# A change to a kernel

A Trainium2 kernel in raw Bass. Each change is traced through the code before it is run; then its result is given, and at the end why.

## The inputs

From the reference program:

~~~python
D_MODEL = 1024
BATCH = 1
SEQ = 256
DEPTH = 2
HEAD_DIM = 64
FOX_HEADS = 8
SB_HEADS = 8
DIFF_HEADS = 4
DIFF_VDIM = 2 * HEAD_DIM
FOX_WIDTH = FOX_HEADS * HEAD_DIM
SB_WIDTH = SB_HEADS * HEAD_DIM
DIFF_QK_WIDTH = DIFF_HEADS * 2 * HEAD_DIM
DIFF_V_WIDTH = DIFF_HEADS * DIFF_VDIM
BRANCH_WIDTH = 512
N_BRANCHES = 3
Q_BLOCK = 128
FFN_DIM = 3584
N_EXPERTS = 8
TOP_K = 2
RMS_EPS = 1e-6
ALIBI_MAX_BIAS = 8.0
N_DENSE = (DEPTH + 1) // 2
N_MOE = DEPTH // 2
SPLIT_SIZES = (FOX_WIDTH, FOX_WIDTH, FOX_WIDTH, FOX_HEADS,
               SB_WIDTH, SB_WIDTH, SB_WIDTH,
               DIFF_QK_WIDTH, DIFF_QK_WIDTH, DIFF_V_WIDTH,
               N_BRANCHES * D_MODEL)
IN_DIM = sum(SPLIT_SIZES)
kernel_name = 'hybrid_fox_stickbreak_diffattn_moe_block'
_drawn_inputs = setup_inputs
def setup_inputs(seed: int = 0) -> dict:
    key = jax.random.key(seed)
    ks = jax.random.split(key, 20)
    f32 = jnp.float32
    def nrm(k, shape, s):
        return jax.random.normal(k, shape, f32) * s
    return {
        'x': nrm(ks[0], (BATCH, SEQ, D_MODEL), 1.0),
        'c': nrm(ks[1], (BATCH, D_MODEL), 1.0),
        'w_ada': nrm(ks[2], (DEPTH, 2, D_MODEL, 3 * D_MODEL), D_MODEL ** -0.5),
        'b_ada': nrm(ks[3], (DEPTH, 2, 3 * D_MODEL), 0.01),
        'norm_g': 1.0 + nrm(ks[4], (DEPTH, 4, D_MODEL), 0.02),
        'w_in': nrm(ks[5], (DEPTH, D_MODEL, IN_DIM), D_MODEL ** -0.5),
        'fox_f_bias': 2.0 + nrm(ks[6], (DEPTH, FOX_HEADS), 0.5),
        'diff_lambda': nrm(ks[7], (DEPTH, 4, HEAD_DIM), 0.1),
        'diff_subln_g': 1.0 + nrm(ks[8], (DEPTH, DIFF_VDIM), 0.02),
        'w_branch': nrm(ks[9], (DEPTH, N_BRANCHES, BRANCH_WIDTH, D_MODEL), BRANCH_WIDTH ** -0.5),
        'w_out': nrm(ks[10], (DEPTH, D_MODEL, D_MODEL), D_MODEL ** -0.5),
        'ffn_w_gate': nrm(ks[11], (N_DENSE, D_MODEL, FFN_DIM), D_MODEL ** -0.5),
        'ffn_w_up': nrm(ks[12], (N_DENSE, D_MODEL, FFN_DIM), D_MODEL ** -0.5),
        'ffn_w_down': nrm(ks[13], (N_DENSE, FFN_DIM, D_MODEL), FFN_DIM ** -0.5),
        'moe_router': nrm(ks[14], (N_MOE, D_MODEL, N_EXPERTS), D_MODEL ** -0.5),
        'moe_w_gate': nrm(ks[15], (N_MOE, N_EXPERTS, D_MODEL, FFN_DIM), D_MODEL ** -0.5),
        'moe_w_up': nrm(ks[16], (N_MOE, N_EXPERTS, D_MODEL, FFN_DIM), D_MODEL ** -0.5),
        'moe_w_down': nrm(ks[17], (N_MOE, N_EXPERTS, FFN_DIM, D_MODEL), FFN_DIM ** -0.5),
    }
def setup_inputs(seed=0):
    import zlib
    import numpy as np
    out = dict(_drawn_inputs(seed))
    spreads = {}
    factors = {}
    for name, (base, spread) in spreads.items():
        noise = np.random.default_rng([zlib.crc32(name.encode()), seed]).standard_normal(out[name].shape)
        drawn = base * np.exp(spread * noise) if base else spread * noise
        out[name] = __import__('jax').numpy.asarray(drawn.astype(out[name].dtype))
    for name, factor in factors.items():
        out[name] = (out[name] * factor).astype(out[name].dtype)
    return out
~~~

## The kernel

This version passes the check below. Parts that the changes do not touch are left out, as marked.

~~~python
import math
from contextlib import ExitStack
import concourse.bass as bass
from concourse import mybir
F32 = mybir.dt.float32
F32R = mybir.dt.float32r
I32 = mybir.dt.int32
ACT = mybir.ActivationFunctionType
ALU = mybir.AluOpType
AX = mybir.AxisListType
P = 128
D = 1024
SEQ = 256
TILES = SEQ // P
KC = D // P
HEAD = 64
NE = 8
FFN = 3584
NB = 512
UC = 2
FB = FFN // NB
HALF = D // NB
FOX, SB, DIFF = range(3)
EPS = 1e-6
MASKED = -float(2 ** 100)
FAR = -1e38
RAW = 6
SPLIT = 4
AHEAD = SPLIT - 1
ADA = 2
ALIGN = 64
LINE = 512
FED_TO_PE = ("h", "hT_hi", "hT_lo", "w_hi", "w_lo", "ada_sum", "ident", "ident_r", "ones", "values_in", "qkT",
# ... lines 34 to 36 left out
MIX_UNITS = 80
STEP_UNITS = 12
PASS_UNITS = STEP_UNITS * FB
MAX_OVER = 3
WIDE = 1024
UNIT = UC * WIDE
MOE_RAW = 6
FT = 4
MOE_ORDER = [("g", 0), ("u", 0), ("g", 1), ("u", 1), ("d", 0), ("g", 2), ("u", 2), ("d", 1), ("g", 3), ("u", 3),
             ("d", 2), ("d", 3)]
MOE_AT = {key: 4 * i for i, key in enumerate(MOE_ORDER)}
MOE_UNITS = 4 * len(MOE_ORDER)
MOE_SIZE = [UNIT // 2 if f == FT - 1 else UNIT for _, f in MOE_ORDER for _ in range(4)]
W_OFF = {}
# ... lines 51 to 55 left out
JOBS = [(kind, n, 0) for n in range(3) for kind in "qkv"]
# ... lines 57 to 60 left out
UNITS = []
# ... lines 62 to 68 left out
JOB_END = {u[0]: i for i, u in enumerate(UNITS)}
HEADS = [(FOX, h) for h in range(8)] + [(SB, h) for h in range(8)] + [(DIFF, h) for h in range(4)]
PAIR_AT = [13, 16, 19, 22] + [26, 29, 32, 35]
SCORE_AT = [at + half for at in PAIR_AT for half in range(2)] + [39, 42, 45, 48]
# ... lines 73 to 77 left out
    for pair, at in enumerate(PAIR_AT):
        ev.append((at, "pair", 2 * pair))
    for k, at in enumerate(SCORE_AT):
# ... lines 81 to 84 left out
    for at, what in zip((5, 6, 8, 9, 17, 18, 21, 24, 28, 29, 34, 37),
                        [(n, qk, t) for n in range(3) for qk in range(2) for t in range(2)]):
# ... lines 87 to 97 left out
GATE_AT = MIX_UNITS - 4
EVENTS = mixer_events()
T_USES = [e[1:] for e in EVENTS if e[1] in ("ff", "cum", "cumT", "qkT", "probsT", "oT")]
T_AT = {key: i for i, key in enumerate(T_USES)}
NT = len(T_USES)
NH = len(HEADS)
ADA_MIX = {0: [(0, 2), (1, 0), (1, 1), (1, 2)], 1: [(2, 2), (3, 0), (3, 1), (3, 2)]}
MIX_PIECES = 4 * KC
FFN_PIECES = 2 * KC
PIECE_AT = [2 + 2 * i for i in range(MIX_PIECES)]
PIECE_LEAD = AHEAD + 2
def region(s, part):
    return part if part < 2 else 2 + s % 2
def build(nc, x, c, w_ada, b_ada, norm_g, w_in, fox_f_bias, diff_lambda, diff_subln_g, w_branch,
# ... lines 112 to 114 left out
    with ctx:
        def sb(name, shape, dt=F32, into=ctx):
            line = LINE if name in FED_TO_PE else ALIGN
            gap = -(-(-nc.sbuf_base // 32) * 32) % line
            if gap:
                into.enter_context(nc.sbuf_tensor(f"before_{name}", [P, gap // 4], F32))
            return into.enter_context(nc.sbuf_tensor(name, shape, dt))
        def sem(name):
            return ctx.enter_context(nc.semaphore(name))
# ... lines 124 to 135 left out
        w_hi = sb("w_hi", [P, SPLIT, UC, NB], F32R)
        w_lo = sb("w_lo", [P, SPLIT, UC, NB], F32R)
# ... lines 138 to 154 left out
        zero_r = sb("zero_r", [P, NB], F32R)
# ... lines 156 to 226 left out
        slot_rows = nc.dram_tensor("slot_rows", [(NE + MAX_OVER + 1) * P, D], F32, kind="Internal").ap()
        out_rows = nc.dram_tensor("out_rows", [(NE + MAX_OVER) * P, D], F32, kind="Internal").ap()
        BLANK = [(slot_rows, b) for b in range(NE + MAX_OVER + 1)] + [(out_rows, NE + j) for j in range(MAX_OVER)]
        ps = ctx.enter_context(nc.psum_tensor("ps", [P, 8, NB], F32))
# ... lines 231 to 234 left out
        hi_ready, lo_ready, unit_used = sem("hi_ready"), sem("lo_ready"), sem("unit_used")
# ... lines 236 to 242 left out
        sums_bcast, gate_ready, shift_ready, scale_ready = (
            sem("sums_bcast"), sem("gate_ready"), sem("shift_ready"), sem("scale_ready"))
        y_squared, y_scaled, y_summed = sem("y_squared"), sem("y_scaled"), sem("y_summed")
        rstd_ready, x_ready, h_ready = sem("rstd_ready"), sem("x_ready"), sem("h_ready")
# ... lines 247 to 274 left out
            def __init__(self, eng, s):
                self.eng, self.s, self.n = eng, s, 0
            def __call__(self, ins):
                self.n += 1
                ins.then_inc(self.s, 1)
                self.eng.wait_ge(self.s, self.n)
        MIX_AT = [0, MIX_UNITS + PASS_UNITS]
        FFN_AT = [MIX_UNITS, 2 * MIX_UNITS + PASS_UNITS]
        PIECE0 = [0, MIX_PIECES, MIX_PIECES + FFN_PIECES]
        BIAS0 = [2, 6, 8]
        GATE_PIECES = [KC, MIX_PIECES, MIX_PIECES + FFN_PIECES + KC]
        MOD_PIECES = [0, 3 * KC, MIX_PIECES + FFN_PIECES, MIX_PIECES + FFN_PIECES + 3 * KC]
        def place(u):
            const, step = u
            return step * STEP_UNITS + const
        def raw_slot(u):
            return u[0] % RAW, raw[:, u[0] % RAW]
        def landings(u):
            const, step = u
            return step * (16 * STEP_UNITS // RAW) + 16 * (const // RAW + 1)
# ... lines 295 to 297 left out
        def moe_place(i, pas):
            return pas * MOE_UNITS + (FFN_AT[1] + i)
        def moe_raw(i):
            s = i % MOE_RAW
            return (raw_wide[:, s] if s < MOE_RAW // 2 else raw_more[:, s - MOE_RAW // 2])[:, 0:MOE_SIZE[i]]
        def moe_landings(i, pas):
            return pas * (16 * MOE_UNITS // MOE_RAW) + 16 * (i // MOE_RAW + 1)
        def moe_w(i):
            s = i % SPLIT
            pair = (hi_wide[:, s], lo_wide[:, s]) if s < SPLIT // 2 else (
                w_hi_more[:, s - SPLIT // 2], w_lo_more[:, s - SPLIT // 2])
            return [w[:, 0:MOE_SIZE[i]] for w in pair]
        def moe_steps(f, pas):
            return pas * FT + (FB + f)
        def chunks(w):
            return w.rearrange("(c p) n -> p c n", p=P)
        def unit_source(layer, i):
            j, c0, _, _ = UNITS[i]
            kind, n, col = JOBS[j]
            if kind == "br":
                w, at = w_branch[layer, n], NB * col
            elif kind == "out":
                w, at = w_out[layer], NB * col
            elif kind == "gl":
                w, at = w_in[layer], W_OFF["gl"] + n * D + NB * col
            else:
                w, at = w_in[layer], W_OFF[f"{kind}{n}"]
            return chunks(w)[:, c0:c0 + UC, at:at + NB]
        def pair(j):
            return (j % 2) * 2 if j < len(JOBS) - 2 else 2 * JOBS[j][2]
        def half_rows(tile, n0=0):
            return tile.rearrange("p (a n) -> p a n", a=HALF)
        def y_block(s, i, t):
            c = i if s % 2 else 1 - i
            return ps[:, 2 * c + t], slice(c * NB, (c + 1) * NB)
        def gate_bank(s):
            return [6, 4, 6, 2][s]
        def y_units(s, i):
            return [MIX_UNITS, MIX_AT[1], FFN_AT[1]][s] - (2 if i == 0 else 0)
        def by_chunk(tile):
            return tile.rearrange("p (a c) k -> p a (c k)", a=HALF)
        def by_tile(hT, c0=0, nc_=KC):
            return hT[:, c0:c0 + nc_, :].rearrange("p c (t k) -> p t c k", t=TILES)
        def ada_rows(s):
            return w_ada[s // 2, s % 2].rearrange("(p k) n -> k p n", k=KC)
        def rows_of_g(layer, k):
            return norm_g[layer, k:k + 1, :].partition_broadcast(P)
        def job_reads(layer, j):
            return 15 * layer + (j + 1 if j < 9 else 9 + (j - 7) // 2)
        def merges(layer, j):
            return 6 * layer + (j - 8) // 2
        block = ctx.enter_context(nc.Block())
        @block.sync
        def _(sp):
            def load_unit(u, src):
                s, slot = raw_slot(u)
                if not (isinstance(u[1], int) and place(u) < RAW):
                    sp.wait_ge(lo_ready, place(u) - RAW + 1)
                sp.dma_start(slot, src).then_inc(raw_landed[s], 16)
            def load_piece(p, s, part, c0):
                if not (isinstance(p[1], int) and p[0] + p[1] < ADA):
                    sp.wait_ge(ada_used, p[1] + (p[0] - ADA + 1))
                w = ada_rows(s)
                row = w[c0] if isinstance(c0, int) else w[bass.ds(c0, 1)].rearrange("o p n -> p (o n)")
                sp.dma_start(ada_piece[:, p[0] % ADA], row[:, part * D:(part + 1) * D]
                             ).then_inc(ada_landed[p[0] % ADA], 16)
            def load_bias(k, s, part):
                if k:
                    sp.wait_ge(bias_used, k)
                sp.dma_start(ada_bias[0:1, :], b_ada[s // 2, s % 2:s % 2 + 1, part * D:(part + 1) * D]
                             ).then_inc(bias_landed, 16)
            def load_g(s):
                sp.wait_ge(scale_ready, s + 1)
                if s < 3:
                    sp.dma_start(g_pre[:], rows_of_g((s + 1) // 2, 2 * ((s + 1) % 2))).then_inc(gpre_landed, 16)
                if s:
                    sp.wait_ge(gate_ready, s)
                sp.dma_start(g_post[:], rows_of_g(s // 2, 2 * (s % 2) + 1)).then_inc(gpost_landed, 16)
            def mixer(layer):
                p = 0
                for i in range(MIX_UNITS):
                    if i == RAW:
                        if layer:
                            sp.wait_ge(y_squared, 8)
                        else:
                            sp.wait_ge(start_used, 2 * KC)
                        sp.dma_start(wff[:], chunks(w_in[layer])[:, :, W_OFF["ff"]:W_OFF["ff"] + 8]
                                     ).then_inc(small_landed, 16)
                        sp.dma_start(f_bias[:], fox_f_bias[layer:layer + 1, :].partition_broadcast(P)
                                     ).then_inc(small_landed, 16)
                        sp.dma_start(dl[:], diff_lambda[layer:layer + 1].partition_broadcast(P)
                                     ).then_inc(small_landed, 16)
                        sp.dma_start(subln[:], diff_subln_g[layer:layer + 1, :].partition_broadcast(P)
                                     ).then_inc(small_landed, 16)
                    if i == RAW + 4:
                        load_g(2 * layer)
                    while p < MIX_PIECES and PIECE_AT[p] + PIECE_LEAD <= i:
                        s, part = ADA_MIX[layer][p // KC]
                        if p % KC == 0:
                            load_bias(BIAS0[2 * layer] + p // KC, s, part)
                        load_piece((PIECE0[2 * layer] + p, 0), s, part, p % KC)
                        p += 1
                    load_unit((MIX_AT[layer] + i, 0), unit_source(layer, i))
                    if layer == 0 and i % 5 == 4 and i // 5 < len(BLANK):
                        rows, b = BLANK[i // 5]
                        sp.dma_start(rows[b * P:(b + 1) * P].rearrange("p (a n) -> p a n", a=HALF),
                                     zero_r[:].bitcast(F32).unsqueeze(1).to_broadcast([P, HALF, NB])
                                     ).then_inc(rows_zeroed, 16)
            def ffn(u0, w_gate, w_up, w_down):
                def wide(at, step, w, cols):
                    for k in range(4):
                        load_unit((u0 + at + k, step), chunks(w)[:, UC * k:UC * (k + 1), cols])
                def down(at, step, f):
                    rows = w_down.rearrange("(f r) n -> f r n", r=NB)
                    rows = rows[f] if isinstance(f, int) else rows[bass.ds(f, 1)].rearrange("o r n -> (o r) n")
                    for k in range(4):
                        load_unit((u0 + at + k, step), chunks(rows)[
                            :, UC * (k % 2):UC * (k % 2 + 1), NB * (k // 2):NB * (k // 2 + 1)])
                wide(0, 0, w_gate, slice(0, NB))
                wide(4, 0, w_up, slice(0, NB))
                load_g(1)
                for part in range(2):
                    load_bias(BIAS0[1] + part, 2, part)
                    load_piece((PIECE0[1] + part, 0), 2, part, 0)
                with sp.Fori(1, FB) as f:
                    wide(8, f - 1, w_gate, bass.ds(f * NB, NB))
                    for part in range(2):
                        load_piece((PIECE0[1] + 2 + part, (f - 1) * 2), 2, part, f)
                    wide(12, f - 1, w_up, bass.ds(f * NB, NB))
                    down(16, f - 1, f - 1)
                for part in range(2):
                    load_piece((PIECE0[1] + 14 + part, 0), 2, part, KC - 1)
                down(PASS_UNITS - 4, 0, FB - 1)
            def expert(w, e):
                return w[0, e] if isinstance(e, int) else w[0][bass.ds(e, 1)].rearrange("o k n -> (o k) n")
            def block_of(rows, b):
                rows = rows.rearrange("(b p) n -> b p n", p=P)
                return rows[b] if isinstance(b, int) else rows[bass.ds(b, 1)].rearrange("o p n -> (o p) n")
            def moe_source(i, e):
                (kind, f), k = MOE_ORDER[i // 4], i % 4
                width = MOE_SIZE[i] // UC
                if kind == "d":
                    rows = MOE_SIZE[i] // WIDE * P
                    at = f * WIDE + k * rows
                    return chunks(expert(moe_w_down, e)[at:at + rows])
                w = expert(moe_w_gate if kind == "g" else moe_w_up, e)
                return chunks(w)[:, UC * k:UC * (k + 1), f * WIDE:f * WIDE + width]
            def moe(pas, e, begun=0):
                first = isinstance(pas, int) and pas == 0
                for i in range(begun, MOE_UNITS):
                    if first and i < MOE_RAW:
                        sp.wait_ge(lo_ready, FFN_AT[1])
                    else:
                        sp.wait_ge(lo_ready, moe_place(i, pas) - MOE_RAW + 1)
                    src = moe_source(i, e)
                    sp.dma_start(moe_raw(i).rearrange("p (c n) -> p c n", n=src.shape[2]), src
                                 ).then_inc(moe_landed[i % MOE_RAW], 16)
                    if i == 12 and not first:
                        sp.wait_ge(out_copied, pas)
                        sp.wait_ge(rows_zeroed, 16 * len(BLANK))
                        sp.dma_start(block_of(out_rows, pas - 1), e_out[:]).then_inc(out_stored, 16)
                    if i == 25:
                        if not first:
                            sp.wait_ge(xT_filled, pas + 2)
                        sp.wait_ge(rows_spread, 64)
                        sp.dma_start(xrow[:], block_of(slot_rows, pas + 1)).then_inc(xrow_landed, 16)
                    if i == 38:
                        if not first:
                            sp.wait_ge(out_stored, pas * 16)
                        sp.sem_inc(out_free, 1)
# ... lines 468 to 479 left out
            mixer(1)
            sp.wait_ge(lo_ready, FFN_AT[1])
            for i in range(MOE_RAW // 2):
                src = moe_source(i, 0)
# ... lines 484 to 501 left out
            for t in range(TILES):
                sp.wait_ge(x_ready, 7 + t)
                sp.dma_start(out[0, t * P:(t + 1) * P, :], xs[:, t]).then_inc(stored, 16)
            sp.wait_ge(stored, 16 * TILES)
        @block.gpsimd
        def _(pool):
# ... lines 508 to 551 left out
            own(nc.gpsimd.iota(slots[:], pattern=[[1, P]], base=0, channel_multiplier=0,
                               allow_small_or_imprecise_dtypes=True))
            own(nc.gpsimd.iota(rank[:], pattern=[[0, TILES], [-1, NE]], base=NE, channel_multiplier=0,
                               allow_small_or_imprecise_dtypes=True))
            nc.gpsimd.iota(index[:], pattern=[[1, NE]], base=0, channel_multiplier=0,
                           allow_small_or_imprecise_dtypes=True).then_inc(moeconst_ready, 1)
            def row_at(q, t):
                return bass.IndirectOffsetOnAxis(ap=row_i[:, q, t:t + 1], axis=0)
            pool.wait_ge(rows_zeroed, 16 * len(BLANK))
            pool.wait_ge(row_ready, 1)
            for t in range(TILES):
                for q in range(2):
                    nc.gpsimd.indirect_dma_start(out=slot_rows, out_offset=row_at(q, t), in_=h[:, t], in_offset=None
                                                 ).then_inc(rows_spread, 16)
            pool.wait_ge(out_last, 16)
            for t in range(TILES):
                for q in range(2):
                    nc.gpsimd.indirect_dma_start(out=y_rows[:, q, t], out_offset=None, in_=out_rows,
                                                 in_offset=row_at(q, t)).then_inc(back_landed[t], 16)
        @block.tensor
        def _(pe):
            mm = nc.tensor.matmul
            def unit(u, banks, stationary, c0, opens, closes):
                s = u[0] % SPLIT
                pe.wait_ge(lo_ready, place(u) + 1)
                for t, bank in enumerate(banks):
                    for k in range(UC):
                        hi, lo = stationary(t, c0 + k)
                        mm(bank, hi, w_hi[:, s, k], start=opens and k == 0, stop=False)
                        mm(bank, hi, w_lo[:, s, k], start=False, stop=False)
                        last = mm(bank, lo, w_hi[:, s, k], start=False, stop=closes and k == UC - 1)
                return last.then_inc(unit_used, 1)
            def of(hi, lo):
                return lambda t, c: (hi[:, c, t * P:(t + 1) * P], lo[:, c, t * P:(t + 1) * P])
            def narrow(o, t, w, chunks_=range(KC)):
                for k in chunks_:
                    for part, x in enumerate(of(hT_hi, hT_lo)(t, k)):
                        last = mm(o, x, w[:, k].rearrange("p a n -> p (a n)"), start=k == 0 and part == 0,
                                  stop=k == KC - 1 and part == 1)
                return last
            def bcast_sum(r, bank):
                for c in range(HALF):
                    last = mm(ps[:, bank + c], ones[:], ada_sum[:, r, c * NB:(c + 1) * NB], start=True, stop=True)
                last.then_inc(sums_bcast, 1)
            def gate(s):
                pe.wait_ge(ada_used, GATE_PIECES[s])
                if s in (0, 2):
                    pe.wait_ge(mT_ready, s + 2)
                bcast_sum(region(s, 2), gate_bank(s))
            def modulation(s):
                if s:
                    pe.wait_ge(ada_used, MOD_PIECES[s])
                    pe.wait_ge(gate_ready, s)
                bcast_sum(1, 6)
                bcast_sum(0, 4)
            def turn_rows(s, half):
                if half == 0:
                    pe.wait_ge(shift_ready, s + 1)
                else:
                    pe.wait_ge(scale_ready, s + 1)
                for t in range(TILES):
                    pe.wait_ge(h_ready, 4 * s + 2 * half + t + 1)
                    for k in range(4):
                        last = nc.tensor.transpose(ps[:, 4 + 2 * half + t, k * P:(k + 1) * P],
                                                   h[:, t, (4 * half + k) * P:(4 * half + k + 1) * P], ident[:])
                    last.then_inc(hT_filled, 1)
            def before_first(s, c0):
                if c0 == UC:
                    turn_rows(s, 1)
                if c0 in (0, 4):
                    pe.wait_ge(hT_ready, 2 * s + 1 + c0 // 4)
            def mixer(layer):
                heads0, uses0 = NH * layer, NT * layer
                def take_t(key):
                    if uses0 + T_AT[key]:
                        pe.wait_ge(t_read, uses0 + T_AT[key])
                def event(e):
                    what, key = e[1], e[1:]
                    if what == "ff":
                        take_t(key)
                        pe.wait_ge(wff_ready, layer + 1)
                        for t in range(TILES):
                            last = narrow(psT[:, 16 * t:16 * t + 16], t, wff_split)
                        last.then_inc(t_filled, 1)
                    elif what == "cum":
                        take_t(key)
                        pe.wait_ge(logf_ready, layer + 1)
                        mm(psT[:, 0:8], tri[:], fgate[:, 3, 0], start=True, stop=True)
                        mm(psT[:, 8:16], ones[:], fgate[:, 3, 0], start=True, stop=False)
                        mm(psT[:, 8:16], tri[:], fgate[:, 3, 1], start=False, stop=True).then_inc(t_filled, 1)
                    elif what == "cumT":
                        take_t(key)
# ... lines 644 to 686 left out
                    elif what == "mergedT":
# ... lines 688 to 699 left out
                        last.then_inc(mT_filled, 1)
                def products(n, chunk, banks):
                    for b in (1, 0):
                        keys = (b + 1) * P
                        for half in range(2):
                            rows = slice(half * HEAD, (half + 1) * HEAD)
                            last = mm(banks[half][:, b * P:b * P + keys], qkT[rows, n, 0, chunk, b * P:(b + 1) * P],
                                      qkT[rows, n, 1, chunk, 0:keys], start=False, stop=True, skip_group_check=True)
                    return last
                def pair_scores(k):
# ... lines 710 to 721 left out
                    for half in range(2):
# ... lines 723 to 726 left out
                        mm(diag, ident_r[:], mask_r[:, branch].unsqueeze(1).to_broadcast([P, TILES, P]),
                           start=branch == SB, stop=False, skip_group_check=True)
                    products(branch, hd // 2, banks).then_inc(scores_done, 2)
                def diff_scores(k):
                    hd = HEADS[k][1]
                    if k == 16:
                        pe.wait_ge(loga_ready, 8 * layer + 8)
                        pe.wait_ge(t_read, uses0 + T_AT[("qkT", DIFF, 1, 1)] + 1)
                    else:
                        pe.wait_ge(exp_done, heads0 + k)
                    banks = [ps[:, 4 + m, 0:3 * P] for m in range(2)]
                    for m in range(2):
                        mm(banks[m], slope_r[:, hd], dist_r[:], start=True, stop=False, skip_group_check=True)
                    products(DIFF % 2, hd, banks).then_inc(scores_done, 1)
                def values(k):
                    branch, hd = HEADS[k]
# ... lines 743 to 753 left out
                    for b in range(TILES):
                        o = psO[:, at + b * width:at + (b + 1) * width]
                        for s in range(b + 1):
                            last = mm(o, probsT[:, k % 2, (b + s) * P:(b + s + 1) * P],
                                      values_in[:, n, s, hd * width:(hd + 1) * width], start=s == 0, stop=s == b)
                    last.then_inc(values_done, 1)
                ev = list(EVENTS)
                for i, (j, c0, opens, closes) in enumerate(UNITS):
                    kind, n, col = JOBS[j]
                    if opens:
# ... lines 764 to 767 left out
                            else:
                                pe.wait_ge(job_read, job_reads(layer, before))
                        if kind == "br":
                            pe.wait_ge(t_read, uses0 + T_AT[("oT", n, 1)] + 1)
                    if kind == "out" and opens:
                        pe.wait_ge(mT_ready, 2 * layer + 1)
                    if kind == "out" and c0 == 4:
                        pe.wait_ge(mT_ready, 2 * layer + 2)
                    sta = of(oT_hi, oT_lo) if kind == "br" else of(hT_hi, hT_lo)
                    b0 = pair(j)
                    if j == 0:
                        before_first(2 * layer, c0)
                    unit((MIX_AT[layer] + i, 0), [ps[:, b0], ps[:, b0 + 1]], sta, c0, opens, closes)
                    while ev and ev[0][0] == i:
                        event(ev.pop(0))
            def ffn(u0):
                tiles = range(TILES)
                gates = [ps[:, 4 + t] for t in tiles]
                ups = [ps[:, 6 + t] for t in tiles]
                downs = [[ps[:, 2 * c + t] for t in tiles] for c in range(HALF)]
                sta = of(hT_hi, hT_lo)
                act_sta = of(aT_hi, aT_lo)
                def wide(at, step, banks):
                    for k in range(4):
                        if at == 0:
                            before_first(1, UC * k)
                        unit((u0 + at + k, step), banks, sta, UC * k, k == 0, k == 3)
                def down(at, step, closes=False):
                    for c in range(HALF):
                        for k in range(2):
                            unit((u0 + at + 2 * c + k, step), downs[c], act_sta, UC * k, False,
                                 closes and k == 1)
                def turn(f):
                    pe.wait_ge(act_done, f + 1)
                    for t in tiles:
                        for k in range(4):
                            last = nc.tensor.transpose(ups[t][:, k * P:(k + 1) * P], act_s[:, t, k * P:(k + 1) * P],
                                                       ident[:])
                    last.then_inc(aT_filled, 1)
                wide(0, 0, gates)
                wide(4, 0, ups)
                turn(0)
                for c in range(HALF):
                    for bank in downs[c]:
                        mm(bank, zero_r[:, 0:P], zero_r[:], start=True, stop=False)
                with pe.Fori(1, FB) as f:
                    wide(8, f - 1, gates)
                    pe.wait_ge(aT_ready, f)
                    wide(12, f - 1, ups)
                    down(16, f - 1)
                    turn(f)
                gate(1)
                pe.wait_ge(aT_ready, FB)
                down(PASS_UNITS - 4, 0, True)
            def moe(pas):
                def group(kind, f, units=range(4)):
                    banks = {"g": [4] if f == FT - 1 else [4, 5], "u": [5] if f == FT - 1 else [6, 7], "d": [0, 1]}[kind]
                    for k in units:
                        i = MOE_AT[kind, f] + k
                        pe.wait_ge(lo_ready, moe_place(i, pas) + 1)
                        whi, wlo = moe_w(i)
                        cols = len(banks) * NB
                        n = MOE_SIZE[i] // cols
                        for b, bank in enumerate(banks):
                            for c in range(n):
                                if kind != "d":
# ... lines 834 to 836 left out
                                else:
                                    hi, lo = eT_hi[:, n * k + c], eT_lo[:, n * k + c]
                                at = slice(c * cols + b * NB, c * cols + (b + 1) * NB)
                                opens = k == 0 and c == 0 and (kind != "d" or f == 0)
                                closes = k == 3 and c == n - 1 and (kind != "d" or f == FT - 1)
                                mm(ps[:, bank], hi, whi[:, at], start=opens, stop=False)
                                mm(ps[:, bank], hi, wlo[:, at], start=False, stop=False)
                                last = mm(ps[:, bank], lo, whi[:, at], start=False, stop=closes)
                        last.then_inc(unit_used, 1)
                def turn(f):
                    pe.wait_ge(act_done, moe_steps(f, pas) + 1)
                    n, bank = (4, 5) if f == FT - 1 else (8, 6)
                    for k in range(n):
                        last = nc.tensor.transpose(ps[:, bank + k // 4, (k % 4) * P:(k % 4 + 1) * P],
                                                   e_act[:, k * P:(k + 1) * P], ident[:])
                    last.then_inc(aT_filled, 1)
# ... lines 853 to 875 left out
                group("g", 3, (0, 1))
                turn(2)
                group("g", 3, (2, 3))
                group("u", 3)
                if isinstance(pas, int):
                    pe.wait_ge(gate_ready, 4)
                pe.wait_ge(xrow_landed, pas * 16 + 16)
                for k in range(KC):
                    last = nc.tensor.transpose(ps[:, 2 + k // 4, (k % 4) * P:(k % 4 + 1) * P],
                                               xrow[:, k * P:(k + 1) * P], ident[:])
                last.then_inc(xT_filled, 1)
                pe.wait_ge(aT_ready, moe_steps(3, pas))
                group("d", 2, (0, 1))
                turn(3)
                group("d", 2, (2, 3))
                pe.wait_ge(aT_ready, moe_steps(4, pas))
                group("d", 3)
            def gather_first():
                pe.wait_ge(rows_picked, 1)
                for k in range(KC):
                    for t in range(TILES):
                        last = mm(ps[:, 6 + k // 4, (k % 4) * P:(k % 4 + 1) * P], h[:, t, k * P:(k + 1) * P],
                                  pick_rows[:, t], start=t == 0, stop=t == TILES - 1)
                    if k % 4 == 3:
                        last.then_inc(xT_filled, 1)
            pe.wait_ge(consts_ready, 1)
            pe.wait_ge(start_used, 2 * KC)
            modulation(0)
            turn_rows(0, 0)
            mixer(0)
            modulation(1)
            turn_rows(1, 0)
            ffn(FFN_AT[0])
            modulation(2)
            turn_rows(2, 0)
            mixer(1)
            modulation(3)
            pe.wait_ge(y_scaled, 12)
            pe.wait_ge(y_squared, 12)
            bcast_sum(region(3, 2), gate_bank(3))
            turn_rows(3, 0)
            pe.wait_ge(wr_ready, 1)
            for half in range(2):
                if half:
                    turn_rows(3, 1)
                pe.wait_ge(hT_ready, 7 + half)
                for t in range(TILES):
                    last = narrow(ps[:, t, 0:2 * NE], t, wr_split, range(4 * half, 4 * half + 4))
            last.then_inc(router_done, 1)
            pe.wait_ge(sel_ready, 1)
            chosen = [route[:, 1, t] for t in range(TILES)]
            mm(ps[:, 1, 0:NE], tri_strict[:], chosen[0], start=True, stop=True)
            mm(ps[:, 1, NE:2 * NE], ones[:], chosen[0], start=True, stop=False)
            mm(ps[:, 1, NE:2 * NE], tri_strict[:], chosen[1], start=False, stop=True)
            mm(ps[:, 1, 2 * NE:3 * NE], ones[:], chosen[0], start=True, stop=False)
            mm(ps[:, 1, 2 * NE:3 * NE], ones[:], chosen[1], start=False, stop=True).then_inc(count_done, 1)
            gather_first()
            moe(0)
            pe.wait_ge(passes_ready, 1)
            passes = pe.value_load(expert_i[0:1, MAX_OVER:MAX_OVER + 1], min_val=NE, max_val=NE + MAX_OVER)
            with pe.Fori(1, passes) as pas:
                moe(pas)
        @block.scalar
        def _(act):
            own = Own(act, act_own)
            go = nc.scalar.activation
            def split(u):
                const, step = u
                act.wait_ge(raw_landed[raw_slot(u)[0]], landings(u))
                if not (isinstance(step, int) and place(u) < SPLIT):
                    act.wait_ge(unit_used, place(u) - SPLIT + 1)
                go(w_hi[:, const % SPLIT], raw_slot(u)[1], ACT.Copy).then_inc(hi_ready, 1)
            done = [0]
            def split_to(n):
                while done[0] < n:
                    split((done[0], 0))
                    done[0] += 1
            def use_silu():
                nc.scalar.preload_act_table_set("silu_and_others")
            def use_exp_ln():
                nc.scalar.preload_act_table_set("natural_log_exp_and_others")
            def close(s):
                if s < 3:
                    junk = gate_s if s == 1 else staged
                    for i in range(HALF):
                        act.wait_ge(unit_used, y_units(s, i))
                        for t in range(TILES):
                            if t:
# ... lines 964 to 978 left out
            def shift(s):
                act.wait_ge(sums_bcast, 2 + 3 * s)
                go(half_rows(mod_shift), ps[:, 4:6], ACT.Copy).then_inc(shift_ready, 1)
            def norm(s):
                for t in range(TILES):
                    if s:
                        act.wait_ge(x_ready, 2 * (s - 1) + t + 1)
                    elif t == 0:
                        act.wait_ge(x_landed, 16)
# ... lines 988 to 1006 left out
            def first_block(i):
                act.wait_ge(moe_landed[i], moe_landings(i, 0))
                go(moe_w(i)[0], moe_raw(i), ACT.Copy).then_inc(hi_ready, 1)
            def mixer(layer):
                heads0, uses0 = NH * layer, NT * layer
                base = MIX_AT[layer]
                def job_wait(j):
                    act.wait_ge(unit_used, base + JOB_END[j] + 1)
                def event(e):
                    what = e[1]
# ... lines 1017 to 1110 left out
                split_to(limit)
            def ffn(u0):
                gates, ups = ps[:, 4:6], ps[:, 6:8]
                def silu(f, at, step):
                    act.wait_ge(unit_used, place((u0 + at, step)))
                    if not isinstance(f, int):
                        act.wait_ge(act_done, f)
                    go(gate_s[:], gates, ACT.Silu).then_inc(silu_done, 1)
                def turned(f):
                    act.wait_ge(aT_filled, f + 1)
                    for t in range(TILES):
                        last = go(by_tile(aT_hi, 0, 4)[:, t], ups[:, t].rearrange("p (c k) -> p c k", k=P), ACT.Copy)
                    last.then_inc(aT_half, 1)
                def splits(at, step, k):
                    for i in range(k):
                        split((u0 + at + i, step))
                splits(3, 0, 4)
                silu(0, 4, 0)
                splits(7, 0, 4)
                turned(0)
                with act.Fori(1, FB) as f:
                    splits(11, f - 1, 4)
                    silu(f, 12, f - 1)
                    splits(15, f - 1, 8)
                    turned(f)
                splits(PASS_UNITS - 1, 0, 1)
            def moe(pas):
                first = isinstance(pas, int)
                def splits(lo, hi):
                    for i in range(lo, hi):
                        act.wait_ge(moe_landed[i % MOE_RAW], moe_landings(i, pas))
                        if not (first and i < SPLIT):
                            act.wait_ge(unit_used, moe_place(i, pas) - SPLIT + 1)
                        go(moe_w(i)[0], moe_raw(i), ACT.Copy).then_inc(hi_ready, 1)
                def silu(f):
                    act.wait_ge(unit_used, moe_place(MOE_AT["g", f] + 4, pas))
                    act.wait_ge(act_done, moe_steps(f, pas))
                    n = 1 if f == FT - 1 else 2
                    go(half_rows(e_gate)[:, 0:n], ps[:, 4:4 + n], ACT.Silu).then_inc(silu_done, 1)
                def turned(f):
                    act.wait_ge(aT_filled, moe_steps(f, pas) + 1)
                    if f == FT - 1:
                        go(eT_hi_end.rearrange("p c k -> p (c k)"), ps[:, 5], ACT.Copy).then_inc(aT_half, 1)
                    else:
                        go(by_chunk(eT_hi), ps[:, 6:8], ACT.Copy).then_inc(aT_half, 1)
                if first:
                    splits(AHEAD, 8)
                else:
                    splits(0, AHEAD)
                    result(pas)
                    splits(AHEAD, 8)
                silu(0)
                splits(8, 13)
                turned(0)
                splits(13, 16)
                silu(1)
                splits(16, 25)
                turned(1)
                splits(25, 28)
                silu(2)
                splits(28, 37)
                turned(2)
                splits(37, 40)
                silu(3)
                splits(40, 44)
                act.wait_ge(xT_filled, pas + 3)
                go(by_chunk(xg_hi), ps[:, 2:4], ACT.Copy).then_inc(xg_half, 1)
                splits(44, 45)
                turned(3)
                splits(45, 48)
            def result(n):
                act.wait_ge(unit_used, n * MOE_UNITS + FFN_AT[1])
                act.wait_ge(out_free, n)
                go(half_rows(e_out), ps[:, 0:2], ACT.Copy).then_inc(out_copied, 1)
# ... lines 1185 to 1221 left out
        def _(dve):
# ... lines 1223 to 1226 left out
            def split(u):
                dve.wait_ge(hi_ready, place(u) + 1)
                tt(w_lo[:, u[0] % SPLIT], raw_slot(u)[1], w_hi[:, u[0] % SPLIT].bitcast(F32), ALU.subtract
                   ).then_inc(lo_ready, 1)
            done = [0]
            def split_to(n):
                while done[0] < n:
                    split((done[0], 0))
                    done[0] += 1
            def piece(p, s, part, c0, bias=None):
                dve.wait_ge(ada_landed[p[0] % ADA], p[1] * (16 // ADA) + 16 * (p[0] // ADA + 1))
                if not (isinstance(p[1], int) and p[0] == 0):
# ... lines 1239 to 1249 left out
            def gate(s):
                bank = gate_bank(s)
                dve.wait_ge(sums_bcast, 3 + 3 * s)
                dve.wait_ge(gpost_landed, 16 * (s + 1))
                tt(half_rows(mod_gate), ps[:, bank:bank + 2], half_rows(g_post), ALU.mult).then_inc(gate_ready, 1)
            def scale(s):
                dve.wait_ge(sums_bcast, 1 + 3 * s)
                dve.wait_ge(gpre_landed, 16 * (s + 1))
                stt(half_rows(mod_scale), ps[:, 6:8], 1.0, half_rows(g_pre), ALU.add, ALU.mult).then_inc(scale_ready, 1)
            def close(s):
                dve.wait_ge(gate_ready, s + 1)
                if s < 3:
                    for i in range(HALF):
                        dve.wait_ge(unit_used, y_units(s, i))
                        for t in (1, 0):
                            if t == 0:
# ... lines 1266 to 1276 left out
                for t in range(TILES):
                    stt(xs[:, t], h[:, t], stat[:, 8 + t:9 + t], xs[:, t], ALU.mult, ALU.add).then_inc(x_ready, 1)
            def norm(s):
                dve.wait_ge(scale_ready, s + 1)
                if s:
                    dve.wait_ge(x_ready, 2 * s)
                def modulate(half, t):
                    cols = slice(half * NB, (half + 1) * NB)
                    if half == 0:
                        dve.wait_ge(rstd_ready, 4 * s + t + 1)
                    own(stt(h[:, t, cols], xs[:, t, cols], stat[:, 14 + t:15 + t], mod_scale[:, cols],
                            ALU.mult, ALU.mult))
                    if half == 0 and t == 0:
                        dve.wait_ge(shift_ready, s + 1)
                    tt(h[:, t, cols], h[:, t, cols], mod_shift[:, cols], ALU.add).then_inc(h_ready, 1)
                def low(half, t):
                    dve.wait_ge(hT_half, 4 * s + 2 * half + t + 1)
                    return tt(by_tile(hT_lo, 4 * half, 4)[:, t],
                              ps[:, 4 + 2 * half + t].rearrange("p (c k) -> p c k", k=P),
                              by_tile(hT_hi, 4 * half, 4)[:, t].bitcast(F32), ALU.subtract)
# ... lines 1297 to 1311 left out
            def mixer(layer):
                heads0, uses0 = NH * layer, NT * layer
                base = MIX_AT[layer]
                def event(e):
# ... lines 1316 to 1416 left out
                    elif what == "merge":
                        _, _, n, col = e
                        j = 9 + 4 * n + 2 * col + 1
                        dve.wait_ge(job_read, job_reads(layer, j - 1))
                        dve.wait_ge(unit_used, base + JOB_END[j] + 1)
                        br = ps[:, pair(j):pair(j) + 2]
                        dst = h[:, :, col * NB:(col + 1) * NB]
# ... lines 1424 to 1440 left out
                for i in range(MIX_UNITS):
# ... lines 1442 to 1445 left out
                    while p < MIX_PIECES and PIECE_AT[p] <= i:
# ... lines 1447 to 1449 left out
                        p += 1
            def ffn(u0):
                ups = ps[:, 6:8]
                def splits(at, step, k):
                    for i in range(k):
                        split((u0 + at + i, step))
                def product(f, at, step):
                    dve.wait_ge(silu_done, f + 1)
                    dve.wait_ge(unit_used, place((u0 + at, step)))
                    tt(act_s[:], gate_s[:], ups, ALU.mult).then_inc(act_done, 1)
                def turned(f):
                    dve.wait_ge(aT_half, f + 1)
                    for t in range(TILES):
                        last = tt(by_tile(aT_lo, 0, 4)[:, t], ups[:, t].rearrange("p (c k) -> p c k", k=P),
                                  by_tile(aT_hi, 0, 4)[:, t].bitcast(F32), ALU.subtract)
                    last.then_inc(aT_ready, 1)
                splits(3, 0, 4)
                for part in range(2):
                    piece((PIECE0[1] + part, 0), 2, part, 0, BIAS0[1] + part)
                splits(7, 0, 4)
                product(0, 8, 0)
                turned(0)
                with dve.Fori(1, FB) as f:
                    splits(11, f - 1, 4)
                    copy(c_cur[:], c_silu[:, bass.ds(f, 1)]).then_inc(ccur_ready, 1)
                    dve.wait_ge(ccur_ready, f)
                    for part in range(2):
                        piece((PIECE0[1] + 2 + part, (f - 1) * 2), 2, part, f)
                    splits(15, f - 1, 4)
                    product(f, 16, f - 1)
                    splits(19, f - 1, 4)
                    turned(f)
                splits(PASS_UNITS - 1, 0, 1)
                gate(1)
                for part in range(2):
                    piece((PIECE0[1] + 14 + part, 0), 2, part, KC - 1)
            def moe_split(i, pas):
                whi, wlo = moe_w(i)
                dve.wait_ge(hi_ready, moe_place(i, pas) + 1)
                tt(wlo, moe_raw(i), whi.bitcast(F32), ALU.subtract).then_inc(lo_ready, 1)
            def moe(pas):
                def splits(lo, hi):
                    for i in range(lo, hi):
                        moe_split(i, pas)
                def product(f):
                    dve.wait_ge(silu_done, moe_steps(f, pas) + 1)
                    dve.wait_ge(unit_used, moe_place(MOE_AT["u", f] + 4, pas))
                    n, bank = (1, 5) if f == FT - 1 else (2, 6)
                    tt(half_rows(e_act)[:, 0:n], half_rows(e_gate)[:, 0:n], ps[:, bank:bank + n], ALU.mult
                       ).then_inc(act_done, 1)
                def turned(f):
                    dve.wait_ge(aT_half, moe_steps(f, pas) + 1)
                    if f == FT - 1:
                        ins = tt(eT_lo_end.rearrange("p c k -> p (c k)"), ps[:, 5],
                                 eT_hi_end.rearrange("p c k -> p (c k)").bitcast(F32), ALU.subtract)
                    else:
                        ins = tt(by_chunk(eT_lo), ps[:, 6:8], by_chunk(eT_hi).bitcast(F32), ALU.subtract)
                    ins.then_inc(aT_ready, 1)
                splits(6 if isinstance(pas, int) else 0, 11)
                product(0)
                splits(11, 13)
                turned(0)
                splits(13, 19)
                product(1)
                splits(19, 25)
                turned(1)
                splits(25, 31)
                product(2)
                splits(31, 37)
                turned(2)
                splits(37, 43)
                product(3)
                splits(43, 44)
                dve.wait_ge(xg_half, pas + 3)
                tt(by_chunk(xg_lo), ps[:, 2:4], by_chunk(xg_hi).bitcast(F32), ALU.subtract).then_inc(xg_ready, 1)
                splits(44, 45)
                turned(3)
                splits(45, 48)
            def pick_first():
                for t in range(TILES):
                    last = ts(pick_rows[:, t], slots[:], route[:, 0, t, 0:1], route[:, 1, t, 0:1],
                              ALU.is_equal, ALU.mult)
                last.then_inc(rows_picked, 1)
# ... lines 1533 to 1557 left out
            def second_passes():
                own(nc.vector.tensor_tensor_scan(rt[:, 11, 0], rt[:, 10, 0], zero_r[:, 0:NE].bitcast(F32), 0.0,
                                                 ALU.add, ALU.add))
                own(ts(expert_f[:, MAX_OVER:MAX_OVER + 1], rt[:, 11, 0, NE - 1:NE], float(NE), None, ALU.add))
                for j in range(MAX_OVER):
                    own(stt(rt[:, 12 + j, 0], rt[:, 11, 0], float(j + 1), rt[:, 10, 0], ALU.is_equal, ALU.mult))
                    own(tt(rt[:, 12 + j, 1], rt[:, 12 + j, 0], index[:], ALU.mult))
                    own(reduce(expert_f[:, j:j + 1], rt[:, 12 + j, 1], AX.X, ALU.add))
                own(copy(expert_i[:, 0:MAX_OVER + 1], expert_f[:, 0:MAX_OVER + 1]))
                dve.sem_inc(passes_ready, 1)
# ... lines 1568 to 1581 left out
            def combine():
                for t in range(TILES):
                    dve.wait_ge(back_landed[t], 32)
                    own(ts(y_rows[:, 0, t], y_rows[:, 0, t], rs[:, 7, t:t + 1], None, ALU.mult))
                    stt(y_rows[:, 0, t], y_rows[:, 1, t], rs[:, 8, t:t + 1], y_rows[:, 0, t], ALU.mult, ALU.add
                        ).then_inc(summed, 1)
                    dve.wait_ge(summed, t + 1)
# ... lines 1589 to 1634 left out
_INS = ["x", "c", "w_ada", "b_ada", "norm_g", "w_in", "fox_f_bias", "diff_lambda", "diff_subln_g", "w_branch",
        "w_out", "ffn_w_gate", "ffn_w_up", "ffn_w_down", "moe_router", "moe_w_gate", "moe_w_up", "moe_w_down"]
_OUTS = [((1, SEQ, D), "float32")]
def kernel(**inputs):
# ... lines 1639 to 1644 left out
    for name in _INS:
        a = _np.ascontiguousarray(inputs[name])
        arrays[f"in_{name}_dram"] = a
        args.append(nc.dram_tensor(f"in_{name}_dram", a.shape, _mybir.dt.from_np(a.dtype), kind="ExternalInput").ap())
    for i, (shape, dtype) in enumerate(_OUTS):
        dt = _mybir.dt.from_np(_np.dtype(dtype))
        args.append(nc.dram_tensor(f"out_{i}_dram", shape, dt, kind="ExternalOutput").ap())
# ... lines 1652 to 1655 left out
~~~

## The check

Each version is built for the chip and then run in the instruction-level simulator with its race detector on. The run must end, and the outputs must be finite and agree with the reference within bounds. A version can fail by a data race, a semaphore race, a deadlock, NaN or inf, wrong values, a read of memory that it has not written, or a refusal by the build. The simulator fills memory that was never written with NaN and refuses most reads of bytes that still belong to an earlier tile.

## Change 1, to the kernel above

~~~diff
--- before.py
+++ after.py
@@ -581,6 +581,21 @@
                         mm(bank, hi, w_lo[:, s, k], start=False, stop=False)
                         last = mm(bank, lo, w_hi[:, s, k], start=False, stop=closes and k == UC - 1)
                 return last.then_inc(unit_used, 1)
+            def unit_by_rows(u, banks, stationary, c0, closes):
+                s = u[0] % SPLIT
+                pe.wait_ge(lo_ready, place(u) + 1)
+                for k in range(UC):
+                    his, los = zip(*[stationary(t, c0 + k) for t in range(TILES)])
+                    last_k = closes and k == UC - 1
+                    for sta, w, ends in ((his, w_hi, False), (his, w_lo, False), (los, w_hi, last_k)):
+                        for turn in range(TILES):
+                            for half in range(2):
+                                rows = slice(half * P // 2, (half + 1) * P // 2)
+                                t = (turn + half) % TILES
+                                last = mm(banks[t], sta[t][rows], w[rows, s, k], start=False,
+                                          stop=ends and turn == 1,
+                                          skip_group_check=True)
+                return last.then_inc(unit_used, 1)
             def of(hi, lo):
                 return lambda t, c: (hi[:, c, t * P:(t + 1) * P], lo[:, c, t * P:(t + 1) * P])
             def narrow(o, t, w, chunks_=range(KC)):
@@ -795,8 +810,8 @@
                 def down(at, step, closes=False):
                     for c in range(HALF):
                         for k in range(2):
-                            unit((u0 + at + 2 * c + k, step), downs[c], act_sta, UC * k, False,
-                                 closes and k == 1)
+                            unit_by_rows((u0 + at + 2 * c + k, step), downs[c], act_sta, UC * k,
+                                         closes and k == 1)
                 def turn(f):
                     pe.wait_ge(act_done, f + 1)
                     for t in tiles:
~~~

### Trace

1. The hunks.
   - Hunk 1 adds `unit_by_rows`. It waits on `lo_ready`, reads slot `s` of `w_hi`/`w_lo` and the stationary tiles, writes two PSUM banks `banks[0]` and `banks[1]`, and increments `unit_used` once. Every matmul is cut into two contractions of 64 partitions, with `start=False` and `skip_group_check=True`.
   - Hunk 2 makes `down` in `ffn` call it in place of `unit`. The banks are `downs[c]`, so 0 and 1 for c=0 and 2 and 3 for c=1. The stationary operands are `aT_hi` and `aT_lo`. The MoE code does not use it.

2. Do the semaphore counts still match? `unit` waited with `pe.wait_ge(lo_ready, place(u) + 1)` and returned `last.then_inc(unit_used, 1)`. The new function has the same wait and one increment. `down` still makes 2·2 = 4 calls. For the first trip f=1, `down(16, 0)` covers constants `u0+16..u0+19` at step 0. A middle trip, f=3, has step 2 and adds 24 to the place. The last trip, f=6, has step 5. The tail `down(PASS_UNITS - 4, 0, True)` has at = 12·7−4 = 80. Each unit adds one increment, so `split` on ScalarE, with `unit_used >= place(u) - SPLIT + 1`, sees unchanged numbers. The counts close.

3. Does the increment cover all the reads and writes of the unit? It hangs on the matmul with k=1, third product, turn=1, half=1. The Trainium skill's TensorE page says that matmuls start and end in program order even when tiled, and that one increment on the last tile is sound. So the release of `w_hi[:, s]`/`w_lo[:, s]` and the final reading of banks 0 to 3 are covered by that increment.

4. Are all terms summed? For one k and one product, the four issues are:
   - turn 0, half 0: rows 0:64, t=0, bank 0.
   - turn 0, half 1: rows 64:128, t=1, bank 1.
   - turn 1, half 0: rows 0:64, t=1, bank 1.
   - turn 1, half 1: rows 64:128, t=0, bank 0.
   Each t receives both halves once, with `sta[t][rows]` and `w[rows, s, k]` on the same partitions. Over three products and two k this is 24 matmuls, 12 per bank, giving hi·hi, hi·lo and lo·hi over 256 contraction rows. The arithmetic equals the old sum up to fp32 order.

5. Are the operands legal? `zip(*[stationary(t, c0 + k) ...])` gives `his` and `los` as tuples of two [128, 128] patterns. `sta[t][rows]` is [64, 128], starting at partition 0 or 64. `w[rows, s, k]` is [64, 512], starting at the same partition. The output is [128, 512] fp32, exactly one 2 KiB bank. `products` already uses 64-row slices, `qkT[rows, n, 0, chunk, ...]`, at the same start partitions. The dtype of the aT tiles is in lines left out, but they are the same tiles as before. No operand fault shows.

6. Are the written bits right with no `start=True`? Before the loop, `mm(bank, zero_r[:, 0:P], zero_r[:], start=True, stop=False)` runs once for each of banks 0 to 3. It writes zeros to all 128 partitions and 512 columns, leaving the bits set. Every later half contraction adds. This holds in the first trip and in the tail.

7. Is the closing flag right? `stop=ends and turn == 1` with `ends` true only for the third product at k=1 of the closing unit. Turn 1, half 0 closes bank 1, and turn 1, half 1 closes bank 0. Each is the last write of its bank. The flag closes correctly.

8. Do the new matmuls conflict with another engine? Banks 0 to 3 carry the down sums while ScalarE and VectorE read `ps[:, 4:6]` and `ps[:, 6:8]` in the loop. The transposes of `turn(f)` write banks 6 and 7. `pe.wait_ge(aT_ready, f)` precedes the first `down` of a trip, so aT is filled. The next overwrite of aT follows `turn(f)`, which PE issues after `down`, and in-order completion closes that.

9. Can matmuls of `unit_by_rows` conflict with each other? A 128-row matmul fills the whole row range, so two of them cannot occupy the array as separate row tiles. A 64-row one occupies only rows 0:64 or 64:128, and the two can run at once. The PSUM page of the Trainium skill says that different row tiles must not access one PSUM bank at the same time, that software has to synchronise them, and that such pairs of one tiling mode into one bank and quadrant raise the collision error. The question is whether the stream holds any such pair with nothing between the two that orders them.

10. Take f=1, c=0, k=0, first product. The stream of (row tile, bank) is (low, 0), (high, 1), (low, 1), (high, 0), and the second product begins (low, 0).
    - (low, 0) beside (high, 1): different banks, harmless.
    - (high, 1) beside (low, 1): different row tiles, same bank 1, all four quadrants, all 512 columns.
    - (high, 0) beside the next product's (low, 0): different row tiles, same bank 0.
    The rotation `t = (turn + half) % TILES` separates the banks only inside a turn. At each turn boundary the bank is handed from the high tile to the low tile.

11. Does timing or a wait separate them? With four columns groups in use and N=512, the low tile becomes free when (low, 0) ends. The TensorE page puts concurrent row tiles about 4 ns apart, so (high, 1) still has its tail to write when (low, 1) may begin. In-order start and in-order end do not make the two disjoint in time. The only wait in the function is `lo_ready` at its head, and the only increment is at its end, so nothing lies between the 24 matmuls. For contrast, `products` writes `banks[half]`: there the low tile keeps one bank and the high tile the other through both turns of `b`, so this pairing never arises.

12. How often is it met? Within a unit, 12 turns give 11 boundaries, each handing one bank across row tiles. It recurs in all four units of `down`, in trips f=1 to 6 and in the tail. The middle trip and the tail have the same stream, with banks 2 and 3 for c=1. It does not depend on data.

13. Edges of the function: `wide` and `turn` before and after use 128-row operands. The last `wide(12, ...)` writes banks 6 and 7 and `turn` writes 6 and 7, disjoint from 0 to 3. The boundary between two units of one c is again (high, 0) then (low, 0), and the `lo_ready` wait there is on VectorE work, not on the earlier matmul.

14. Weighing: counts, sums, bits, operand shapes and flags all close, so deadlock, wrong values and a build refusal have no support. What remains is two row tiles accumulating into one PSUM bank with no semaphore between them, starting at the first `down` unit on every schedule. The forecast is a PSUM bank conflict reported as a data race. The residual doubt is whether the detector accepts TensorE queue order for such pairs.

Verdict before the run: it fails with a data race (chance of passing: 20 in 100).

### Result

The version failed with a data race.

~~~text
PsumBankConflict: PSUM bank conflict (core 0): PE WRITE(ps) and the earlier PE WRITE(ps) both use PSUM bank 1, partitions 0-31, and nothing orders them: the earlier instruction is PE instruction #1533 and engine PE is only synchronized with PE instructions through #1495. PSUM collision: two Tensor Engine matmuls from different row tiles (stationary operands at SBUF partitions 64 and 0, tiling mode 64x128) write the same PSUM bank quadrant (partitions 0-127 and 0-127) without ordering. The PE array runs different row tiles of one tiling mode concurrently; on trn2 this is NRT error 1004 (PSUM_COLLISION) at 4 or more fp32 columns per matmul and silently wrong sums at 1-2 columns.
Prior Instruction I-3910 :  PE Matmult out=[dt.float32@ps_set+512:[[4096, 128], [1, 512]]] in=[dt.float32r@w_hi_set+262144:[[4096, 64], [1, 512]], dt.float32r@aT_hi_set+65664:[[1024, 64], [1, 128]]] start_tensor_calc=False stop_tensor_calc=False tile_size=(64, 128) tile_position=(64, 0) 
Current Instruction I-3911 :  PE Matmult out=[dt.float32@ps_set+512:[[4096, 128], [1, 512]]] in=[dt.float32r@w_hi_set:[[4096, 64], [1, 512]], dt.float32r@aT_hi_set+128:[[1024, 64], [1, 128]]] start_tensor_calc=False stop_tensor_calc=False tile_size=(64, 128) tile_position=(0, 0) 
~~~

## Trying a fix

Steps 9 to 11 found this fault. Prior I-3910 is (high, 1) at `tile_position=(64, 0)`, PE #1533. Current I-3911 is (low, 1) at (0, 0). Both write bank 1, and PE is synchronized only through #1495. Each handover of a bank between row tiles needs a completion wait.

~~~diff
--- before.py
+++ after.py
@@ -234,4 +234,5 @@
         moe_landed = [sem(f"moe_landed{i}") for i in range(MOE_RAW)]
         hi_ready, lo_ready, unit_used = sem("hi_ready"), sem("lo_ready"), sem("unit_used")
+        rows_turned = sem("rows_turned")
         ada_landed = [sem(f"ada_landed{i}") for i in range(ADA)]
         ada_used, bias_landed, bias_used = sem("ada_used"), sem("bias_landed"), sem("bias_used")
@@ -582,17 +583,20 @@
                         last = mm(bank, lo, w_hi[:, s, k], start=False, stop=closes and k == UC - 1)
                 return last.then_inc(unit_used, 1)
-            def unit_by_rows(u, banks, stationary, c0, closes):
+            def unit_by_rows(u, banks, stationary, c0, closes, turned):
                 s = u[0] % SPLIT
                 pe.wait_ge(lo_ready, place(u) + 1)
-                for k in range(UC):
-                    his, los = zip(*[stationary(t, c0 + k) for t in range(TILES)])
-                    last_k = closes and k == UC - 1
-                    for sta, w, ends in ((his, w_hi, False), (his, w_lo, False), (los, w_hi, last_k)):
-                        for turn in range(TILES):
+                first = c0 // UC % TILES
+                for turn in (first, 1 - first):
+                    if turn != first:
+                        last.then_inc(rows_turned, 1)
+                        pe.wait_ge(rows_turned, turned)
+                    for k in range(UC):
+                        his, los = zip(*[stationary(t, c0 + k) for t in range(TILES)])
+                        last_k = closes and k == UC - 1 and turn != first
+                        for sta, w, ends in ((his, w_hi, False), (his, w_lo, False), (los, w_hi, last_k)):
                             for half in range(2):
                                 rows = slice(half * P // 2, (half + 1) * P // 2)
                                 t = (turn + half) % TILES
-                                last = mm(banks[t], sta[t][rows], w[rows, s, k], start=False,
-                                          stop=ends and turn == 1,
+                                last = mm(banks[t], sta[t][rows], w[rows, s, k], start=False, stop=ends,
                                           skip_group_check=True)
                 return last.then_inc(unit_used, 1)
@@ -809,8 +813,9 @@
                         unit((u0 + at + k, step), banks, sta, UC * k, k == 0, k == 3)
                 def down(at, step, closes=False):
+                    before = 4 * (FB - 1) if closes else step * 4
                     for c in range(HALF):
                         for k in range(2):
                             unit_by_rows((u0 + at + 2 * c + k, step), downs[c], act_sta, UC * k,
-                                         closes and k == 1)
+                                         closes and k == 1, before + (2 * c + k + 1))
                 def turn(f):
                     pe.wait_ge(act_done, f + 1)
~~~

Each unit now has one handover, behind a wait on its own completed matmuls. The second unit of a pair starts with the assignment the first ended with, and the next trip also matches. `rows_turned` counts 1 to 24 in the loop and 25 to 28 in the tail. Each unit still issues 24 matmuls and one `unit_used` increment. New risks are the extra semaphore, the register-based count and a hidden conflict where tiling modes change; all look small. Chance of passing: 86 in 100.

The patched version stopped with an error in the simulator.

~~~text
RuntimeError: Attempt to read from psum tensor ps but that data is in the middle of an accumulation group. 
~~~

### A second try, on top of the first

The bank conflict is not reported again; a fault that it hid shows. The message names a read of `ps` inside an open accumulation group, but neither instruction nor bank. Before the loop `mm(bank, zero_r[:, 0:P], zero_r[:], start=True, stop=False)` opens a checked group in each of banks 0 to 3. In the closing units the last `los` products of turn 0 carry `stop=True`, the low rows into `banks[0]` and the high rows into `banks[1]`, so the flags do close both. But all 24 matmuls carry `skip_group_check=True`, from change 1; likely they leave the group record untouched, and the zero matmul's group stays open until `close(1)` reads the sums. In the printed score code opener and products all skip, so no checked group stays open. The repair tried here makes the closing writes count, so the flag goes.

~~~diff
--- before.py
+++ after.py
@@ -598,6 +598,5 @@
                                 rows = slice(half * P // 2, (half + 1) * P // 2)
                                 t = (turn + half) % TILES
-                                last = mm(banks[t], sta[t][rows], w[rows, s, k], start=False, stop=ends,
-                                          skip_group_check=True)
+                                last = mm(banks[t], sta[t][rows], w[rows, s, k], start=False, stop=ends)
                 return last.then_inc(unit_used, 1)
             def of(hi, lo):
~~~

Every half contraction now joins the group that the zero matmul opened, as the 128-row matmuls of `unit` did, and each bank is stopped once, by its last write. The group check is on again for these writes. The waits on `rows_turned` and the counts do not change. The risk is that the check treats 64-row tiles in a group opened by 128 rows differently, or that the open record has another source. Chance of passing: 77 in 100.

The patched version passed the check.

The run confirms both cures, though not on a chip. Removing `skip_group_check=True` was run alone; the new order and the `rows_turned` wait were not run apart. The patch cures the bank conflict and keeps the row tiles. It gives up overlap across the one handover in each unit. Waiting at every turn boundary of the old loop, those between units included, should order the pairs too, but was not run. The second try changes no operand, order or wait: it only lets the group check count the closing writes. On trn2 the closing flag has no observable effect and a synchronised read inside an open group is allowed, so that fault is one of the check; the cure that a chip needs is in the first try. That `close(1)` makes the refused read rests on left-out lines.

## Why change 1 failed

The PSUM page of the Trainium skill gives the rule: two matmuls from different row tiles of one tiling mode may not write one PSUM bank and quadrant unordered. Tensor Engine queue order does not order such a pair. Before the change, `unit` used 128-row operands in `down`, which leave no second row tile.

The runs showed a second fault, with its own rule: a group opened by a checked matmul has to be closed, before its data is read, by a write that the check also counts. The zero matmul opened one group per bank, and `unit` closed it with ordinary matmuls. In `unit_by_rows` the `stop` flags were placed rightly, but `skip_group_check=True` kept them from counting. Taking that flag away, with nothing else changed, made the version pass.

The bank conflict is real on trn2 as well: the PSUM page measured this kind of pairing as error 1004 at 4 or more fp32 columns per matmul. This kernel itself was not run on one.

The trace in hindsight. The forecast was right. Step 10 decided it, and step 9 supplied the rule. Step 14's doubt, whether the detector accepts queue order for such pairs, is settled: it does not. Step 5 left the dtype of the aT tiles to omitted lines; the message shows `aT_hi_set` as float32r. The run of the change stopped at the first pair, so the later handovers in steps 10, 12 and 13 were never reached in that form. Step 12 says that each boundary hands over one bank. Both banks change row tile there; one bank is only the count of those whose two writes are next to each other in the stream.

Step 7 placed the `stop` flags rightly but did not ask whether matmuls with `skip_group_check=True` close a group that the checked zero matmul of step 6 had opened. They do not, so its "The flag closes correctly" does not hold in the check, nor does step 14 where it relies on it. The first try kept that flag and met the second fault; the patched version drops it and passes.

To carry over. When a change splits a matmul's contraction into row tiles, write out the stream of (row tile, bank) across turn, product and unit boundaries, and look for one quadrant of a bank passing from one row tile to the other with no semaphore between. Rotating banks inside a turn does not cover the boundary. Then see that the matmul that closes each accumulation group is under the same group check as the one that opened it.
